# A change to a kernel

A Trainium2 kernel in Tile. Each change is traced through the code before it is run; then its result is given, and at the end why.

## The inputs

From the reference program:

~~~python
D_MODEL = 1024
BATCH = 1
SEQ = 1024
DEPTH = 2
N_MIXERS = 4
N_PER_MIXER = tuple((DEPTH - m + N_MIXERS - 1) // N_MIXERS for m in range(N_MIXERS))
PLE_DIM = 256
ROPE_THETA = 10000.0
EPS = 1e-6
Q_BLOCK = 128
D_FF = (-((-8 * D_MODEL) // 3) + 255) // 256 * 256
GLA_HEADS = 4
GLA_DK = D_MODEL // 2
GLA_DV = D_MODEL
GLA_HK = GLA_DK // GLA_HEADS
GLA_HV = GLA_DV // GLA_HEADS
GLA_RANK = 16
GLA_TAU = 16.0
GLA_CHUNK = 64
GLA_IN = 2 * GLA_DK + 2 * GLA_DV + 2 * GLA_RANK
DIFF_HEAD_DIM = 64
DIFF_HEADS = D_MODEL // (2 * DIFF_HEAD_DIM)
DIFF_IN = 3 * D_MODEL
SSD_D_INNER = 2 * D_MODEL
SSD_HEAD_DIM = 64
SSD_HEADS = SSD_D_INNER // SSD_HEAD_DIM
SSD_GROUPS = 8
SSD_STATE = 128
SSD_CONV = 5
SSD_CHUNK = 128
SSD_CONV_DIM = SSD_D_INNER + 2 * SSD_GROUPS * SSD_STATE
SSD_IN = SSD_D_INNER + SSD_CONV_DIM + 2 * SSD_HEADS
DIL_PAIRS = ((128, 1), (512, 4), (2048, 16))
DIL_GROUPS = len(DIL_PAIRS)
DIL_HEADS = 16
DIL_HEAD_DIM = 64
DIL_IN = 3 * DIL_GROUPS * DIL_WIDTH
~~~

The reference program's inputs, by name, type and shape:

~~~text
x: float32 [1, 1024, 1024]
p: float32 [2, 1, 1024, 256]
norm_mix: float32 [2, 1024]
norm_ffn: float32 [2, 1024]
ffn_w_in: float32 [2, 1024, 5632]
ffn_w_out: float32 [2, 2816, 1024]
ple_norm: float32 [2, 1024]
ple_w_gate: float32 [2, 1024, 1024]
ple_w_proj: float32 [2, 256, 1024]
gla_w_in: float32 [1, 1024, 3104]
gla_w_gate_f: float32 [1, 16, 512]
gla_b_gate_f: float32 [1, 512]
gla_w_gate_b: float32 [1, 16, 512]
gla_b_gate_b: float32 [1, 512]
gla_g_out: float32 [1, 256]
gla_w_out: float32 [1, 1024, 1024]
diff_w_in: float32 [1, 1024, 3072]
diff_g_q: float32 [1, 2, 64]
diff_g_k: float32 [1, 2, 64]
diff_lam_q1: float32 [1, 64]
diff_lam_k1: float32 [1, 64]
diff_lam_q2: float32 [1, 64]
diff_lam_k2: float32 [1, 64]
diff_g_sub: float32 [1, 128]
diff_w_out: float32 [1, 1024, 1024]
ssd_w_in: float32 [0, 1024, 6208]
ssd_conv_w: float32 [0, 5, 4096]
ssd_conv_b: float32 [0, 4096]
ssd_dt_bias_f: float32 [0, 32]
ssd_a_log_f: float32 [0, 32]
ssd_dt_bias_b: float32 [0, 32]
ssd_a_log_b: float32 [0, 32]
ssd_d: float32 [0, 32]
ssd_g_norm: float32 [0, 2048]
ssd_w_out: float32 [0, 2048, 1024]
dil_w_in: float32 [0, 1024, 9216]
dil_g_q: float32 [0, 3, 64]
dil_g_k: float32 [0, 3, 64]
dil_w_out: float32 [0, 1024, 1024]
~~~

## The kernel

This version passes the check below. Parts that the changes do not touch are left out, as marked.

~~~python
import itertools
import math
from contextlib import ExitStack
import concourse.bass as bass
import concourse.tile as tile
from concourse import mybir
from concourse._compat import with_exitstack
F32 = mybir.dt.float32
F32R = mybir.dt.float32r
U32 = mybir.dt.uint32
AF = mybir.ActivationFunctionType
ALU = mybir.AluOpType
AX = mybir.AxisListType
PSUM = bass.MemoryType.PSUM
DRAM = bass.MemoryType.DRAM
P = 128
S = 1024
D = 1024
KT = D // P
NT = S // P
DFF = 2816
NJ = DFF // P
NG = NJ // 2
EPS = 1e-6
GH = 4
GDV = 256
CH = 64
NC = S // CH
TAU = 16.0
Q_SCALE = 128 ** -0.5
PACE = 3.1
DH = 8
LAMBDA_INIT = 0.8 - 0.6 * math.exp(-0.3)
ATT_SCALE = 64 ** -0.5
ALL = slice(None)
def f32(ap):
    return ap.bitcast(F32)
def sl(i, n=P):
    return slice(i * n, (i + 1) * n)
def both(pair, *idx):
    return pair[0][idx], pair[1][idx]
@with_exitstack
# ... lines 43 to 52 left out
):
# ... lines 54 to 56 left out
    const = ctx.enter_context(tc.tile_pool(name="const", bufs=1))
    praw = ctx.enter_context(tc.tile_pool(name="praw", bufs=4))
    pw = ctx.enter_context(tc.tile_pool(name="pw", bufs=6))
    ph = ctx.enter_context(tc.tile_pool(name="ph", bufs=8))
    tiny = ctx.enter_context(tc.tile_pool(name="tiny", bufs=4))
    psA = ctx.enter_context(tc.tile_pool(name="psA", bufs=2, space=PSUM))
    psB = ctx.enter_context(tc.tile_pool(name="psB", bufs=4, space=PSUM))
    dram = ctx.enter_context(tc.tile_pool(name="dram", bufs=1, space=DRAM))
    ident = const.tile([P, P], F32, name="ident")
    nc.sync.dma_start(ident, c_ident)
    identr = const.tile([P, P], F32R, name="identr")
    nc.vector.tensor_copy(identr, ident)
    mhalf = const.tile([P, 8], F32, name="mhalf")
    nc.vector.memset(mhalf, -0.5)
    def ptA(name):
        return psA.tile([P, 2, 512], F32, tag="A", name=name)
    def ptB(name):
        return psB.tile([P, 512], F32, tag="B", name=name)
    def ht(name, shape=None):
        return ph.tile([P] + (shape or [D]), F32, tag="h", name=name)
    def rawt(name, shape=None):
        return praw.tile([P] + (shape or [D]), F32, tag="raw", name=name)
    def open_pool(name, side="left"):
        return tc.alloc_tile_pool(name=name, bufs=1, side=side, reuse_waits="tile")
    def hi_lo(src, hi, lo, lo_eng=None):
        nc.scalar.copy(hi, src)
        (lo_eng or nc.vector).tensor_tensor(lo, src, f32(hi), ALU.subtract)
    def load_w(fill, shape, name, pool=None, tag="w", bufs=6, lo_eng=None):
        raw = rawt(name + "_raw", shape)
        for dst, src in fill(raw):
            nc.sync.dma_start(dst, src)
        hi = (pool or pw).tile([P] + shape, F32R, tag=tag, name=name + "_hi", bufs=bufs)
        lo = (pool or pw).tile([P] + shape, F32R, tag=tag, name=name + "_lo", bufs=bufs)
        hi_lo(raw, hi, lo, lo_eng or nc.gpsimd)
        return hi, lo
    def w_cols(w, k0, nk, c0, ncol):
        return w[k0 * P:(k0 + nk) * P, c0:c0 + ncol].rearrange("(k p) f -> p k f", p=P)
    def load_cols(w, k0, nk, c0, ncol, name):
        return load_w(lambda r: [(r, w_cols(w, k0, nk, c0, ncol))], [nk, ncol], name)
    def mm3(ps, lhs, rhs, start, stop):
        (lh, ll), (rh, rl) = lhs, rhs
        nc.tensor.matmul(ps, lh, rl, start=start, stop=False)
        nc.tensor.matmul(ps, ll, rh, start=False, stop=False)
        nc.tensor.matmul(ps, lh, rh, start=False, stop=stop)
    def rstd_of(ss, n, scale, name):
        r = tiny.tile([P, n], F32, tag=f"rstd{n}", name=name)
        nc.gpsimd.tensor_scalar(r, ss, scale, EPS, ALU.mult, ALU.add)
        nc.gpsimd.tensor_tensor(r, r, mhalf[:, :n], op=ALU.pow)
        return r
    def load_g(row, name):
        g = const.tile([P, D], F32, tag="grow", name=name)
        nc.sync.dma_start(g, row.partition_broadcast(P))
        return g
    def transpose_t(xn, hi, lo, name):
        for j in range(2):
            ps = ptB(f"{name}_tp{j}").rearrange("p (k t) -> p k t", t=P)
            for i in range(4):
                nc.tensor.transpose(ps[:, i, :], xn[:, sl(j * 4 + i)], ident)
            hi_lo(ps, hi[:, sl(j, 4), :], lo[:, sl(j, 4), :])
    def norm_t(h, g, hilo, name):
        xn = rawt(name + "_xn")
        ss = tiny.tile([P, 1], F32, tag="ss", name=name + "_ss")
        nc.scalar.activation(xn, h, AF.Square, accum_out=ss)
        r = rstd_of(ss, 1, 1.0 / D, name + "_r")
        nc.vector.scalar_tensor_tensor(xn, h, r, g, ALU.mult, ALU.mult)
        transpose_t(xn, hilo[0], hilo[1], name)
    def half_tiles(pool, half, name):
        return tuple(pool.tile([P, KT, 512], F32R, tag=f"x{half}{i}", name=f"{name}{half}{i}") for i in range(2))
    def hx_t(hx, t):
        return both(hx[t // 4], ALL, ALL, sl(t % 4))
    def hx_kt(hx, k, t):
        return both(hx[t // 4], ALL, k, sl(t % 4))
    def hx_k(hx, k, half):
        return both(hx[half], ALL, k)
    def dump(i, h):
        if dbg is not None:
            for t in range(NT):
                nc.sync.dma_start(dbg[i, sl(t), :], h[t])
    def gla(hx, hx_pool, norm_half):
        w_in, w_out = gla_w_in[0], gla_w_out[0]
        pool = open_pool("gla")
        mf = pool.tile([P, P], F32, name="mf")
        nc.sync.dma_start(mf, c_mask)
        reset = pool.tile([P, 512], F32, name="reset")
        nc.vector.memset(reset, 1.0)
        nc.vector.memset(reset.rearrange("p (c i) -> p c i", i=P)[:, :, 0:1], 0.0)
        scores = pool.tile([P, NT, P], F32, name="scores")
        ob = pool.tile([P, NT, GDV], F32, name="ob")
        wg = pool.tile([64, 512], F32, name="wg")
# ... lines 146 to 148 left out
        bg = const.tile([P, 2, GH], F32, name="bg")
        nc.sync.dma_start(bg[:, 0, :], gla_b_gate_f[0].rearrange("(h p) -> p h", p=P))
        nc.sync.dma_start(bg[:, 1, :], gla_b_gate_b[0].rearrange("(h p) -> p h", p=P))
        gout = pool.tile([P, GDV], F32, name="gout")
        nc.sync.dma_start(gout, gla_g_out[0].partition_broadcast(P))
        rs = const.tile([P, GH, NT], F32, name="rs")
        o_dram = dram.tile([S, D], F32, name="o_dram")
        r_dram = dram.tile([S, D], F32, name="r_dram")
        zT = pool.tile([64, S], F32, name="zT")
# ... lines 158 to 161 left out
        wz = tuple(pw.tile([P, KT, 64], F32R, tag="w", name=f"wz{i}") for i in range(2))
        hi_lo(zraw, wz[0], wz[1], nc.gpsimd)
        for half in range(2):
# ... lines 165 to 170 left out
        class W:
            def __init__(self, c0, ncol, name):
                self.c0, self.ncol, self.name = c0, ncol, name
                self.nk = 1024 // ncol
                self.raw, self.pair = {}, {}
            def load(self):
                for i in range(KT // self.nk):
                    self.raw[i] = rawt(f"{self.name}_raw{i}", [self.nk, self.ncol])
                    nc.sync.dma_start(self.raw[i], w_cols(w_in, i * self.nk, self.nk, self.c0, self.ncol))
            def split(self, i):
                pair = tuple(pw.tile([P, self.nk, self.ncol], F32R, tag="w", name=f"{self.name}_{i}{j}") for j in range(2))
                raw = self.raw.pop(i)
                nc.scalar.copy(pair[0], raw)
                for c in (sl(0, self.nk // 2), sl(1, self.nk // 2)):
                    nc.gpsimd.tensor_tensor(pair[1][:, c], raw[:, c], f32(pair[0][:, c]), ALU.subtract)
                self.pair[i] = pair
            def parts(self):
                return range(KT // self.nk)
            def at(self, k):
                return both(self.pair[k // self.nk], ALL, k % self.nk)
        def trans_proj(w, dst, key, nm):
            t = ht(nm + "T", [2, 512])
            dst[key] = t.rearrange("p a b -> p (a b)")
            ps = ptA(nm + "ps")
            for half in range(2):
                for k in range(KT):
                    mm3(ps[:, half, :], w.at(k), hx_k(hx, k, half), k == 0, k == KT - 1)
                    yield 0.65
            nc.scalar.copy(t, ps)
        def tok_proj(w, emit, nm):
            for g in range(NT - 2, -1, -2):
                ps = ptA(nm + f"ps{g}").rearrange("p a (b f) -> p (a b) f", f=GDV)
                for i in (1, 0):
                    for k in range(KT):
                        mm3(ps[:, i, :], hx_kt(hx, k, g + i), w.at(k), k == 0, k == KT - 1)
                        if k % 2:
                            yield 0.65
                emit(g, ps[:, 0:2, :])
        def v_out(h):
            def emit(t, ps):
                v = pool.tile([P, 2, GDV], F32, tag="v", name=f"v{h}_{t}", bufs=7)
                nc.scalar.copy(v, ps)
                vt[h, t], vt[h, t + 1] = v[:, 0, :], v[:, 1, :]
            return emit
        def r_out(h):
            def emit(t, ps):
                r = pool.tile([P, 2, GDV], F32, tag="r", name=f"r{h}_{t}", bufs=2)
                nc.scalar.copy(r, ps)
                nc.sync.dma_start(r_dram[t * P:(t + 2) * P, sl(h, GDV)].rearrange("(b p) f -> p b f", p=P), r)
            return emit
# ... lines 221 to 248 left out
        def gates(h, d):
            B = ht(f"B{h}_{d}")
# ... lines 251 to 279 left out
            m = pool.tile([P, 3, NT], F32, tag="mid", name=f"mid{h}_{d}", bufs=4)
# ... lines 281 to 288 left out
        st = {}
        cur = {}
        def prep(h, d, t):
# ... lines 292 to 294 left out
            ex = pool.tile([P, 2, P], F32, tag="ex", name="ex" + nm, bufs=2)
# ... lines 296 to 299 left out
            qk = tuple(pool.tile([P, 2, P], F32R, tag=f"qk{i}", name=f"qk{i}{nm}", bufs=3) for i in range(2))
            hi_lo(ex, qk[0], qk[1])
            vv = tuple(pool.tile([P, GDV], F32R, tag=f"vv{i}", name=f"vv{i}{nm}", bufs=2) for i in range(2))
            st["x", h, d, t] = (ex, qk, vv)
        def score(h, d, t):
# ... lines 305 to 308 left out
            ku = tuple(pool.tile([P, P], F32R, tag=f"ku{i}", name=f"ku{i}{nm}", bufs=2) for i in range(2))
# ... lines 310 to 316 left out
            else:
                nc.vector.copy_predicated(scores[:, t, :], mf.bitcast(U32), sp[:, :P])
                pT = tuple(pool.tile([P, P], F32R, tag=f"p{i}", name=f"p{i}{nm}", bufs=2) for i in range(2))
                hi_lo(scores[:, t, :], pT[0], pT[1])
                st["p", h, d, t] = pT
        def update(h, d, t, last):
# ... lines 323 to 331 left out
            w = pool.tile([P, GDV], F32, tag="wst", name="wst" + nm, bufs=2)
# ... lines 333 to 337 left out
            s2 = tuple(pool.tile([P, GDV], F32R, tag=f"s{i}", name=f"s{i}{nm}", bufs=2) for i in range(2))
# ... lines 339 to 341 left out
        def output(h, d, t):
# ... lines 343 to 355 left out
            o = pool.tile([P, GDV], F32, tag="o", name="o" + nm, bufs=2)
# ... lines 357 to 362 left out
            nc.sync.dma_start(o_dram[sl(t), sl(h, GDV)], o)
        def run(gen):
            for _ in gen:
                pass
# ... lines 367 to 374 left out
        def pump(amount):
            nonlocal due
            due += amount
            while due > 0:
                c = next(filler, None)
                if c is None:
                    return
                due -= c
        E = mybir.EngineType
# ... lines 384 to 422 left out
        def gate_t(t):
            o, r = rawt(f"go{t}o", [GH, GDV]), rawt(f"go{t}r", [GH, GDV])
            nc.sync.dma_start(o.rearrange("p a b -> p (a b)"), o_dram[sl(t), :])
            nc.sync.dma_start(r.rearrange("p a b -> p (a b)"), r_dram[sl(t), :])
            nc.scalar.activation(r, r, AF.Silu)
            for h in range(GH):
                nc.vector.scalar_tensor_tensor(o[:, h, :], o[:, h, :], rs[:, h, t:t + 1], r[:, h, :], ALU.mult, ALU.mult)
            return o.rearrange("p a b -> p (a b)")
        return hs, out_tiles(hs, wo, gate_t, "go"), pool
    def out_tiles(hs, wo, source, nm):
        src, pair = {}, {}
        for i in range(NT + 2):
            if i < NT:
                src[i] = source(i)
            if 1 <= i <= NT:
                pair[i - 1] = tuple(pw.tile([P, KT, P], F32R, tag="w", name=f"{nm}t{i}{j}") for j in range(2))
# ... lines 439 to 448 left out
    def ffn(layer, hs, hx, hx_pool):
        w_in, w_out = ffn_w_in[layer], ffn_w_out[layer]
        left = open_pool(f"ffn{layer}")
        acts, wos = {}, {}
        def in_proj(j):
            nm = f"f{layer}_{j}"
            ws = [load_cols(w_in, 0, KT, c + j * P, P, f"{nm}w{i}") for i, c in enumerate((0, DFF))]
            pair = tuple(left.tile([P, S], F32R, tag="act", name=f"{nm}a{i}", bufs=6) for i in range(2))
            wos[j] = load_w(lambda r: [(r, w_out[sl(j), :])], [D], nm + "o", left, "wo", 4)
            sil = left.tile([P, 2, 512], F32, tag="sil", name=nm + "sil", bufs=2)
            pss = []
            for w in ws:
                ps = ptA(nm + "ps")
                for half in range(2):
                    for k in range(KT):
                        mm3(ps[:, half, :], both(w, ALL, k), hx_k(hx, k, half), k == 0, k == KT - 1)
                pss.append(ps)
            for half in range(2):
                nc.scalar.activation(sil[:, half, :], pss[0][:, half, :], AF.Silu)
                nc.vector.tensor_tensor(sil[:, half, :], sil[:, half, :], pss[1][:, half, :], ALU.mult)
                hi_lo(sil[:, half, :], pair[0][:, sl(half, 512)], pair[1][:, sl(half, 512)])
            acts[j] = pair
        def out_tile(g, t):
            for n in range(2):
                ps = ptB(f"f{layer}o{g}_{t}_{n}")
                cs = sl(n, 512)
                for i, j in enumerate((2 * g, 2 * g + 1)):
                    mm3(ps, both(acts[j], ALL, sl(t)), both(wos[j], ALL, cs), i == 0, i == 1)
                nc.vector.tensor_tensor(hs[t][:, cs], hs[t][:, cs], ps, ALU.add)
        for j in range(NJ):
            in_proj(j)
            if j >= 2 and j % 2 == 0:
                for t in range(NT):
                    out_tile(j // 2 - 1, t)
        hx_pool.release()
        def tiles():
            for t in range(NT):
                out_tile(NG - 1, t)
                yield t
        return tiles(), left
    def ple_weights(layer):
        right = open_pool(f"plew{layer}", "right")
        wgt = [load_w(lambda r, k=k: [(r, ple_w_gate[layer][sl(k), :])], [D], f"pg{layer}{k}", right, f"pg{k}", 2)
               for k in range(KT)]
        wpr = [load_w(lambda r, k=k: [(r, ple_w_proj[layer][sl(k), :])], [D], f"pp{layer}{k}") for k in range(2)]
        return right, wgt, wpr
    def ple_norm_t(layer, h, g, t, scr):
        nm = f"pn{layer}{t}"
        pair = tuple(scr.tile([P, KT, P], F32R, tag=f"pn{i}", name=f"{nm}{i}", bufs=2) for i in range(2))
        norm_t(h, g, pair, nm)
        pt = scr.tile([P, 256], F32, tag="pt", name=nm + "pt", bufs=2)
        nc.sync.dma_start(pt, p[layer, 0][sl(t), :])
        ps = ptB(nm + "pps")
        for i in range(2):
            nc.tensor.transpose(ps[:, sl(i)], pt[:, sl(i)], ident)
        pp = tuple(scr.tile([P, 256], F32R, tag=f"pp{i}", name=f"{nm}pp{i}", bufs=2) for i in range(2))
        hi_lo(ps[:, 0:256], pp[0], pp[1])
        return pair, pp
    def ple_t(layer, h, t, normed, wgt, wpr, scr):
        nm = f"pl{layer}{t}"
        pair, pp = normed
        sig = scr.tile([P, 2, 512], F32, tag="sig", name=nm + "sig")
        ps = ptA(nm + "g")
        for n in range(2):
            for k in range(KT):
                mm3(ps[:, n, :], both(pair, ALL, k), both(wgt[k], ALL, sl(n, 512)), k == 0, k == KT - 1)
            nc.scalar.activation(sig[:, n, :], ps[:, n, :], AF.Sigmoid)
        for n in range(2):
            pps = ptB(f"{nm}p{n}")
            for k in range(2):
                mm3(pps, both(pp, ALL, sl(k)), both(wpr[k], ALL, sl(n, 512)), k == 0, k == 1)
            nc.vector.tensor_tensor(sig[:, n, :], sig[:, n, :], pps, ALU.mult)
            nc.vector.tensor_tensor(h[:, sl(n, 512)], h[:, sl(n, 512)], sig[:, n, :], ALU.add)
    def diff(hx, close_hx, h_dram):
        w_in, w_out = diff_w_in[0], diff_w_out[0]
        pool = open_pool("diff")
        o_dram = dram.tile([S, D], F32, name="od_dram")
        gqk = pool.tile([P, 256], F32, name="gqk")
        nc.sync.dma_start(gqk[:, 0:128], diff_g_q[0].rearrange("a b -> (a b)").partition_broadcast(P))
        nc.sync.dma_start(gqk[:, 128:256], diff_g_k[0].rearrange("a b -> (a b)").partition_broadcast(P))
        nc.vector.tensor_scalar(gqk[:, 0:128], gqk[:, 0:128], ATT_SCALE, None, ALU.mult)
        gsub = pool.tile([P, P], F32, name="gsub")
        nc.sync.dma_start(gsub, diff_g_sub[0].partition_broadcast(P))
        nc.vector.tensor_scalar(gsub, gsub, 1.0 - LAMBDA_INIT, None, ALU.mult)
        lam = rawt("lam", [6, 64])
        for i, a in enumerate((diff_lam_q1, diff_lam_q2, diff_lam_k1, diff_lam_k2)):
            nc.sync.dma_start(lam[:, i, :], a[0].partition_broadcast(P))
        nc.vector.tensor_tensor(lam[:, 4:6, :], lam[:, 0:2, :], lam[:, 2:4, :], ALU.mult)
        ls = const.tile([P, 2], F32, name="ls")
        nc.vector.tensor_reduce(ls, lam[:, 4:6, :], AX.X, ALU.add)
        nc.scalar.activation(ls, ls, AF.Exp)
        neglam = const.tile([P, 1], F32, name="neglam")
        nc.vector.tensor_tensor(neglam, ls[:, 1:2], ls[:, 0:1], ALU.subtract)
        nc.vector.tensor_scalar(neglam, neglam, -LAMBDA_INIT, None, ALU.add)
        N = DH * NT
        wq, wv, kst, qs, vs, st = {}, {}, {}, {}, {}, {}
        raws = {}
        g4 = lambda z: z.rearrange("p (g d) -> p g d", d=64)
        sw = lambda z: z.rearrange("p (g s d) -> p g s d", s=2, d=32)
        def load_raw(hh, i):
            if hh >= DH:
                return
            if i < 2:
                r = rawt(f"dqk{hh}{i}_raw", [4, 256])
                nc.sync.dma_start(r[:, :, 0:P], w_cols(w_in, 4 * i, 4, hh * P, P))
                nc.sync.dma_start(r[:, :, P:256], w_cols(w_in, 4 * i, 4, D + hh * P, P))
            else:
                r = rawt(f"dv{hh}_raw", [KT, P])
                nc.sync.dma_start(r, w_cols(w_in, 0, KT, 2 * D + hh * P, P))
            raws[hh, i] = r
        def split_hi(hh, i):
            if hh >= DH:
                return
            shape = [KT, P] if i == 2 else [4, 256]
            src, tag = (ph, "h") if i == 0 and hh % 2 == 0 else (pw, "w")
            pair = tuple(src.tile([P] + shape, F32R, tag=tag, name=f"dw{hh}{i}{j}") for j in range(2))
            wq[hh, i] = pair
            nc.scalar.copy(pair[0], raws[hh, i])
        def split_lo(hh, i, eng, part=None):
            if hh >= DH:
                return
            pair, raw = wq[hh, i], raws[hh, i]
            c = ALL if part is None else sl(part, raw.shape[1] // 2)
            eng.tensor_tensor(pair[1][:, c], raw[:, c], f32(pair[0][:, c]), ALU.subtract)
        def att_s(i):
            h, t = divmod(i, NT)
            pss = []
            for c in range(2):
                ps = ptA(f"da{h}_{t}s{c}")
                for n in range(2):
                    for s in range(2):
                        nc.tensor.matmul(ps[:, n, :], qs[i][:, c, :], kst[h][:, 2 * c + s, sl(n, 512)],
                                         start=s == 0, stop=s == 1)
                pss.append(ps)
            mx = tiny.tile([P, 2], F32, tag="mx", name=f"da{i}mx")
            l = tiny.tile([P, 2], F32, tag="l", name=f"da{i}l")
            st["s", i] = (pss, mx, l, [])
        def att_max(i):
            pss, mx, l, es = st["s", i]
            for c in range(2):
                nc.vector.tensor_reduce(mx[:, c:c + 1], pss[c], AX.XY, ALU.max, negate=True)
        def att_exp(i, c):
            pss, mx, l, es = st["s", i]
            e = ph.tile([P, 2, 512], F32, tag="h", name=f"da{i}e{c}")
            nc.scalar.activation(e, pss[c], AF.Exp, bias=mx[:, c:c + 1], accum_out=l[:, c:c + 1])
            es.append(e)
        def att_coef(i):
            pss, mx, l, es = st["s", i]
            r = tiny.tile([P, 2], F32, tag="rl", name=f"da{i}r")
            nc.vector.reciprocal(r, l)
            cf = tiny.tile([P, 1], F32, tag="cf", name=f"da{i}cf")
            nc.vector.scalar_tensor_tensor(cf, l[:, 0:1], neglam, r[:, 1:2], ALU.mult, ALU.mult)
            st["c", i] = (r, cf)
        def att_d(i):
            es = st.pop(("s", i))[3]
            r, cf = st.pop(("c", i))
            nc.vector.scalar_tensor_tensor(es[0], es[1], cf, es[0], ALU.mult, ALU.add)
            st["d", i] = (es[0].rearrange("p a b -> p (a b)"), r)
        def att_t(i):
            e, r = st.pop(("d", i))
            pss = []
            for j in range(2):
                ps = ptB(f"da{i // NT}_{i % NT}_tp{j}").rearrange("p (k t) -> p k t", t=P)
                for k in range(4):
                    nc.tensor.transpose(ps[:, k, :], e[:, sl(j * 4 + k)], ident)
                pss.append(ps)
            dt = tuple(ph.tile([P, KT, P], F32R, tag="h", name=f"da{i}dt{j}") for j in range(2))
            st["t", i] = (pss, dt, r)
        def att_hi(i, j):
            pss, dt, r = st["t", i]
            nc.scalar.copy(dt[0][:, sl(j, 4), :], pss[j])
        def att_lo(i, j):
            pss, dt, r = st["t", i]
            nc.vector.tensor_tensor(dt[1][:, sl(j, 4), :], pss[j], f32(dt[0][:, sl(j, 4), :]), ALU.subtract)
        def att_v(i):
            h, t = divmod(i, NT)
            pss, (dh, dl), r = st.pop(("t", i))
            v = [vs[h * NT + k] for k in range(KT)]
            av = ptB(f"da{h}_{t}av")
            for k in range(KT):
                nc.tensor.matmul(av[:, 0:256], dh[:, k, :], v[k], start=k == 0, stop=k == KT - 1)
                if k < KT - 1:
                    nc.tensor.matmul(av[:, 0:P], dl[:, k, :], v[k][:, 0, :], start=False, stop=False)
                if k == KT - 2:
                    nc.tensor.matmul(av[:, 0:P], dl[:, k + 1, :], v[k + 1][:, 0, :], start=False, stop=False)
            st["v", i] = (av, r)
        def att_o(i):
            av, r = st.pop(("v", i))
            o = pool.tile([P, P], F32, tag="o", name=f"da{i}o", bufs=2)
            nc.scalar.activation(o, av[:, 0:P], AF.Copy, scale=r[:, 0:1])
            nc.vector.scalar_tensor_tensor(o, av[:, P:256], r[:, 0:1], o, ALU.mult, ALU.add)
            ss = tiny.tile([P, 1], F32, tag="ss", name=f"da{i}ss")
            nc.scalar.activation(av[:, 384:512], o, AF.Square, accum_out=ss)
            st["o", i] = (o, rstd_of(ss, 1, 1.0 / P, f"da{i}rr"))
        def att_out(i):
            h, t = divmod(i, NT)
            o, rr = st.pop(("o", i))
            nc.vector.scalar_tensor_tensor(o, o, rr, gsub, ALU.mult, ALU.mult)
            nc.sync.dma_start(o_dram[sl(t), sl(h)], o)
        def pr_mm(u):
            h, t = divmod(u, NT)
            ps = ptB(f"dp{h}_{t}")
            for k in range(KT):
                mm3(ps[:, 0:256], hx_kt(hx, k, t), both(wq[h, k // 4], ALL, k % 4), k == 0, k == KT - 1)
            for k in range(KT):
                mm3(ps[:, 256:384], hx_kt(hx, k, t), both(wq[h, 2], ALL, k), k == 0, k == KT - 1)
            tmp = rawt(f"dp{u}tmp", [4, 256])
            rope = pool.tile([P, 2, 64], F32, tag="rope", name=f"rope{u}", bufs=2)
            nc.sync.dma_start(rope, c_rope[t])
            vs[u] = pool.tile([P, 2, P], F32R, tag="v", name=f"dv{u}", bufs=17)
            st["p", u] = (ps, tmp, rope)
        def pr_sq(u):
            ps, tmp, rope = st["p", u]
            nc.scalar.activation(tmp[:, 0, :], ps[:, 0:256], AF.Square)
        def pr_r(u):
            ps, tmp, rope = st["p", u]
            ss = tiny.tile([P, 4], F32, tag="ss4", name=f"dp{u}ss")
            nc.vector.tensor_reduce(ss, g4(tmp[:, 0, :]), AX.X, ALU.add)
            st["r", u] = rstd_of(ss, 4, 1.0 / 64, f"dp{u}r")
        def pr_vhi(u):
            nc.scalar.copy(vs[u][:, 0, :], st["p", u][0][:, 256:384])
        def pr_n(u):
            ps, tmp, rope = st["p", u]
            r = st.pop(("r", u))
            nc.vector.tensor_tensor(g4(tmp[:, 1, :]), g4(ps[:, 0:256]), r.unsqueeze(2).broadcast_to([P, 4, 64]), ALU.mult)
            nc.vector.tensor_tensor(vs[u][:, 1, :], ps[:, 256:384], f32(vs[u][:, 0, :]), ALU.subtract)
        def pr_rope(u):
            ps, tmp, rope = st["p", u]
            qk, a, b = tmp[:, 1, :], tmp[:, 2, :], tmp[:, 3, :]
            nc.gpsimd.tensor_tensor(qk, qk, gqk, ALU.mult)
            nc.gpsimd.tensor_tensor(g4(a), g4(qk), rope[:, 0:1, :].broadcast_to([P, 4, 64]), ALU.mult)
            for s in range(2):
                nc.gpsimd.tensor_tensor(sw(b)[:, :, s, :], sw(qk)[:, :, 1 - s, :],
                                        rope[:, 1:2, sl(s, 32)].broadcast_to([P, 4, 32]), ALU.mult)
        def pr_add(u):
            tmp = st["p", u][1]
            nc.vector.tensor_tensor(tmp[:, 2, :], tmp[:, 2, :], tmp[:, 3, :], ALU.add)
        def pr_hl(u):
            a = st.pop(("p", u))[1][:, 2, :]
            hl = pool.tile([P, 4, 192], F32R, tag="hl", name=f"hl{u}", bufs=1)
            nc.scalar.copy(hl[:, :, 0:64], g4(a))
            nc.gpsimd.tensor_tensor(hl[:, :, 64:128], g4(a), f32(hl[:, :, 0:64]), ALU.subtract)
            nc.gpsimd.tensor_copy(hl[:, 2:4, 128:192], f32(hl[:, 2:4, 0:64]))
            st["hl", u] = hl
        def pr_t(u):
            h, t = divmod(u, NT)
            hl = st.pop(("hl", u))
            if t == 0:
                kst[h] = pool.tile([P, 4, S], F32R, tag="kst", name=f"kst{h}", bufs=2)
            tp = ptB(f"dp{h}_{t}tk").bitcast(F32R).rearrange("p (c t) -> p c t", t=P)
            for c in range(2):
                for s in range(2):
                    nc.tensor.transpose(tp[:, 2 * c + s, :], hl[:, 2 + c, s * 64:s * 64 + P], identr)
            nc.scalar.copy(kst[h][:, :, sl(t)], f32(tp))
            tp = ptB(f"dp{h}_{t}tq").bitcast(F32R).rearrange("p (c t) -> p c t", t=P)
            for c in range(2):
                nc.tensor.transpose(tp[:, c, :], hl[:, c, 0:P], identr)
            qs[u] = pool.tile([P, 2, P], F32R, tag="q", name=f"dq{u}", bufs=9)
            nc.scalar.copy(qs[u], f32(tp[:, 0:2, :]))
        def step(i):
            cur, pa, ppa = (0 <= j < N for j in (i, i - 1, i - 2))
            u, pu = i + 9, i + 8
            has_u, has_pu = u < N, 0 <= pu < N
            hh, ut = divmod(u, NT)
            if has_u and ut == 2:
                load_raw(hh + 1, 0)
            if has_u and ut == 5:
                load_raw(hh + 1, 1)
            if has_u and ut == 6:
                load_raw(hh + 1, 2)
            if cur:
                att_s(i)
            if ppa:
                att_o(i - 2)
            if cur:
                att_max(i)
            if pa:
                att_t(i - 1)
                att_hi(i - 1, 0)
            if cur:
                att_exp(i, 0)
            if has_pu:
                pr_add(pu)
                pr_hl(pu)
            if pa:
                att_lo(i - 1, 0)
                att_hi(i - 1, 1)
            if cur:
                att_exp(i, 1)
            if pa:
                att_lo(i - 1, 1)
            if ppa:
                att_out(i - 2)
            if has_u:
                pr_mm(u)
            if cur:
                att_coef(i)
            if has_u:
                pr_sq(u)
                pr_r(u)
            if cur:
                att_d(i)
            if has_u:
                pr_vhi(u)
                pr_n(u)
                pr_rope(u)
            if has_pu:
                pr_t(pu)
            if pa:
                att_v(i - 1)
            if has_u and ut == 5:
                split_hi(hh + 1, 0)
                split_lo(hh + 1, 0, nc.gpsimd, 0)
            if has_u and ut == 6:
                split_lo(hh + 1, 0, nc.gpsimd, 1)
            if has_u and ut == 7:
                split_hi(hh + 1, 1)
                split_lo(hh + 1, 1, nc.vector)
                split_hi(hh + 1, 2)
                split_lo(hh + 1, 2, nc.gpsimd)
        for j in range(3):
            load_raw(0, j)
            split_hi(0, j)
            split_lo(0, j, nc.gpsimd)
        E = mybir.EngineType
        with tc.manual_schedule(engines={E.PE, E.DVE, E.Activation, E.Pool}):
            for i in range(-9, N + 2):
                step(i)
        close_hx[1]()
        pool.release()
        close_hx[0]()
        pool = open_pool("diffo")
        wo = [load_w(lambda r, k=k: [(r, w_out[sl(k), :])], [D], f"dwo{k}", pool, f"wo{k}", 2,
                     nc.vector if k % 2 else nc.gpsimd) for k in range(KT)]
        hs = []
        for t in range(NT):
            h = ht(f"h2_{t}")
            nc.sync.dma_start(h, h_dram[sl(t), :])
            hs.append(h)
        def load_o(t):
            o = rawt(f"do{t}")
            nc.sync.dma_start(o, o_dram[sl(t), :])
            return o
        return hs, out_tiles(hs, wo, load_o, "do"), pool
    hx_pool = open_pool("hxg", "right")
    hx = [half_tiles(hx_pool, i, "hxg") for i in range(2)]
    g = load_g(norm_mix[0], "gm0")
    xs = []
    for t in range(NT):
        xt = ht(f"x{t}")
        nc.sync.dma_start(xt, x[sl(t), :])
        xs.append(xt)
    def norm_half(half):
        for t in range(4 * half, 4 * half + 4):
            norm_t(xs[t], g, hx_t(hx, t), f"nx{t}")
    hs, tiles, left = gla(hx, hx_pool, norm_half)
    h_dram = dram.tile([S, D], F32, name="h_dram")
    for layer in range(2):
        hx_pool = open_pool(f"hxf{layer}", "right")
        hx = [half_tiles(hx_pool, i, f"hxf{layer}") for i in range(2)]
        g = load_g(norm_ffn[layer], f"gf{layer}")
        for t in tiles:
            norm_t(hs[t], g, hx_t(hx, t), f"nf{layer}{t}")
        dump(3 * layer, hs)
        left.release()
        tiles, left = ffn(layer, hs, hx, hx_pool)
        g = load_g(ple_norm[layer], f"gp{layer}")
        wright, wgt, wpr = ple_weights(layer)
        for t in tiles:
            pass
        dump(3 * layer + 1, hs)
        left.release()
# ... lines 821 to 824 left out
        if layer == 0:
            g2 = scr.tile([P, D], F32, name="g2")
            nc.sync.dma_start(g2, norm_mix[1].partition_broadcast(P))
        normed = {}
        for t in range(NT + 1):
            if t < NT:
                normed[t] = ple_norm_t(layer, hs[t], g, t, scr)
            if t >= 1:
                u = t - 1
                ple_t(layer, hs[u], u, normed[u], wgt, wpr, scr)
                dst = h_dram if layer == 0 else out
                nc.sync.dma_start(dst[sl(u), :], hs[u])
                if layer == 0 and u < 4:
                    norm_t(hs[u], g2, both(hx0, ALL, ALL, sl(u)), f"nd{u}")
        dump(3 * layer + 2, hs)
# ... lines 840 to 849 left out
_INS = ['x', 'p', 'norm_mix', 'norm_ffn', 'ffn_w_in', 'ffn_w_out', 'ple_norm', 'ple_w_gate', 'ple_w_proj',
# ... lines 851 to 853 left out
_OUTS = [((1, 1024, 1024), 'float32')]
# ... lines 855 to 861 left out
    rope = np.stack([np.concatenate([cos, cos], 1), np.concatenate([-sin, sin], 1)], 1)
    rope = rope.reshape(NT, P, 2, 64)
# ... lines 864 to 868 left out
def kernel(**inputs):
# ... lines 870 to 878 left out
    for name, a in given.items():
        arrays[f"in_{name}_dram"] = a
        args.append(nc.dram_tensor(f"in_{name}_dram", a.shape, _mybir.dt.from_np(a.dtype), kind="ExternalInput").ap())
    for i, (shape, dtype) in enumerate(_OUTS):
        dt = _mybir.dt.from_np(_np.dtype(dtype))
        args.append(nc.dram_tensor(f"out_{i}_dram", shape, dt, kind="ExternalOutput").ap())
# ... lines 885 to 889 left out
~~~

## The check

Each version is built for the chip and then run in the instruction-level simulator with its race detector on. The run must end, and the outputs must be finite and agree with the reference within bounds. A version can fail by a data race, a semaphore race, a deadlock, NaN or inf, wrong values, a read of memory that it has not written, or a refusal by the build. The simulator fills memory that was never written with NaN and refuses most reads of bytes that still belong to an earlier tile. Tile gives a tile its slot at its first write; tiles of one tag take their slots in the order in which the code first writes them, while other ready work may be reordered; a deadlock over slots is found when the kernel is built.

## Change 1, to the kernel above

~~~diff
--- before.py
+++ after.py
@@ -523,11 +523,11 @@
         w_in, w_out = diff_w_in[0], diff_w_out[0]
         pool = open_pool("diff")
         o_dram = dram.tile([S, D], F32, name="od_dram")
-        gqk = pool.tile([P, 256], F32, name="gqk")
+        gd = const.tile([P, D], F32, tag="grow", name="gd")
+        gqk, gsub = gd[:, 0:256], gd[:, 256:384]
         nc.sync.dma_start(gqk[:, 0:128], diff_g_q[0].rearrange("a b -> (a b)").partition_broadcast(P))
         nc.sync.dma_start(gqk[:, 128:256], diff_g_k[0].rearrange("a b -> (a b)").partition_broadcast(P))
         nc.vector.tensor_scalar(gqk[:, 0:128], gqk[:, 0:128], ATT_SCALE, None, ALU.mult)
-        gsub = pool.tile([P, P], F32, name="gsub")
         nc.sync.dma_start(gsub, diff_g_sub[0].partition_broadcast(P))
         nc.vector.tensor_scalar(gsub, gsub, 1.0 - LAMBDA_INIT, None, ALU.mult)
         lam = rawt("lam", [6, 64])
@@ -543,33 +543,67 @@
         N = DH * NT
         wq, wv, kst, qs, vs, st = {}, {}, {}, {}, {}, {}
         raws = {}
+        v_dram = dram.tile([S, D], F32, name="v_dram")
         g4 = lambda z: z.rearrange("p (g d) -> p g d", d=64)
         sw = lambda z: z.rearrange("p (g s d) -> p g s d", s=2, d=32)
+        def v_load(b, i):
+            if b < 4:
+                raws["v", b, i] = r = rawt(f"dwv{b}{i}_raw", [4, 256])
+                nc.sync.dma_start(r, w_cols(w_in, 4 * i, 4, 2 * D + b * 256, 256))
+        def v_split(b, i):
+            if b >= 4:
+                return
+            raw = raws.pop(("v", b, i))
+            wv[b, i] = tuple(ht(f"dwv{b}{i}{j}", [4, 256]) for j in range(2))
+            hi, lo = (w.bitcast(F32R) for w in wv[b, i])
+            nc.scalar.copy(hi, raw)
+            nc.gpsimd.tensor_tensor(lo, raw, f32(hi), ALU.subtract)
+        def values():
+            for b in range(4):
+                for half in range(2):
+                    ps = ptA(f"dv{b}{half}").rearrange("p a (b f) -> p (a b) f", f=256)
+                    for i in range(4):
+                        for k in range(KT):
+                            w = tuple(w.bitcast(F32R)[:, k % 4] for w in wv[b, k // 4])
+                            mm3(ps[:, i, :], hx_kt(hx, k, 4 * half + i), w, k == 0, k == KT - 1)
+                        if half == 0 and i == 0:
+                            v_load(b + 1, 0)
+                        if i == 2:
+                            v_split(b + 1, half)
+                            if half == 0:
+                                v_load(b + 1, 1)
+                        if i < 3:
+                            yield
+                    v = pw.tile([P, 4, 256], F32, tag="w", name=f"dvo{b}{half}")
+                    nc.scalar.copy(v, ps)
+                    nc.sync.dma_start(v_dram[half * 512:(half + 1) * 512, sl(b, 256)]
+                                      .rearrange("(k p) f -> p k f", p=P), v)
+                    yield
+        def load_v(h):
+            if h < DH:
+                raws["h", h] = r = rawt(f"dv{h}_raw", [NT, P])
+                nc.sync.dma_start(r, v_dram[:, sl(h)].rearrange("(k p) f -> p k f", p=P))
+        def split_v(h):
+            if h < DH:
+                raw = raws.pop(("h", h))
+                vs[h] = tuple(pw.tile([P, NT, P], F32R, tag="w", name=f"dv{h}{j}") for j in range(2))
+                hi_lo(raw, vs[h][0], vs[h][1], nc.gpsimd)
         def load_raw(hh, i):
-            if hh >= DH:
-                return
-            if i < 2:
-                r = rawt(f"dqk{hh}{i}_raw", [4, 256])
+            if hh < DH:
+                raws[hh, i] = r = rawt(f"dqk{hh}{i}_raw", [4, 256])
                 nc.sync.dma_start(r[:, :, 0:P], w_cols(w_in, 4 * i, 4, hh * P, P))
                 nc.sync.dma_start(r[:, :, P:256], w_cols(w_in, 4 * i, 4, D + hh * P, P))
-            else:
-                r = rawt(f"dv{hh}_raw", [KT, P])
-                nc.sync.dma_start(r, w_cols(w_in, 0, KT, 2 * D + hh * P, P))
-            raws[hh, i] = r
         def split_hi(hh, i):
-            if hh >= DH:
-                return
-            shape = [KT, P] if i == 2 else [4, 256]
-            src, tag = (ph, "h") if i == 0 and hh % 2 == 0 else (pw, "w")
-            pair = tuple(src.tile([P] + shape, F32R, tag=tag, name=f"dw{hh}{i}{j}") for j in range(2))
-            wq[hh, i] = pair
-            nc.scalar.copy(pair[0], raws[hh, i])
+            if hh < DH:
+                src, tag = (ph, "h") if hh % 2 else (pw, "w")
+                pair = tuple(src.tile([P, 4, 256], F32R, tag=tag, name=f"dw{hh}{i}{j}") for j in range(2))
+                wq[hh, i] = pair
+                nc.scalar.copy(pair[0], raws[hh, i])
         def split_lo(hh, i, eng, part=None):
-            if hh >= DH:
-                return
-            pair, raw = wq[hh, i], raws[hh, i]
-            c = ALL if part is None else sl(part, raw.shape[1] // 2)
-            eng.tensor_tensor(pair[1][:, c], raw[:, c], f32(pair[0][:, c]), ALU.subtract)
+            if hh < DH:
+                pair, raw = wq[hh, i], raws[hh, i]
+                c = ALL if part is None else sl(part, 2)
+                eng.tensor_tensor(pair[1][:, c], raw[:, c], f32(pair[0][:, c]), ALU.subtract)
         def att_s(i):
             h, t = divmod(i, NT)
             pss = []
@@ -594,7 +628,7 @@
             es.append(e)
         def att_coef(i):
             pss, mx, l, es = st["s", i]
-            r = tiny.tile([P, 2], F32, tag="rl", name=f"da{i}r")
+            r = tiny.tile([P, 2], F32, tag="rl", name=f"da{i}r", bufs=6)
             nc.vector.reciprocal(r, l)
             cf = tiny.tile([P, 1], F32, tag="cf", name=f"da{i}cf")
             nc.vector.scalar_tensor_tensor(cf, l[:, 0:1], neglam, r[:, 1:2], ALU.mult, ALU.mult)
@@ -603,59 +637,66 @@
             es = st.pop(("s", i))[3]
             r, cf = st.pop(("c", i))
             nc.vector.scalar_tensor_tensor(es[0], es[1], cf, es[0], ALU.mult, ALU.add)
-            st["d", i] = (es[0].rearrange("p a b -> p (a b)"), r)
+            st["d", i] = es[0].rearrange("p a b -> p (a b)")
+            st["l", i] = r
         def att_t(i):
-            e, r = st.pop(("d", i))
+            e = st.pop(("d", i))
             pss = []
             for j in range(2):
                 ps = ptB(f"da{i // NT}_{i % NT}_tp{j}").rearrange("p (k t) -> p k t", t=P)
                 for k in range(4):
                     nc.tensor.transpose(ps[:, k, :], e[:, sl(j * 4 + k)], ident)
                 pss.append(ps)
-            dt = tuple(ph.tile([P, KT, P], F32R, tag="h", name=f"da{i}dt{j}") for j in range(2))
-            st["t", i] = (pss, dt, r)
+            if i % 2 == 0:
+                st["dt"] = tuple(pool.tile([P, KT, 2, P], F32R, tag=f"dt{j}", name=f"da{i}dt{j}") for j in range(2))
+            st["t", i] = (pss, st["dt"])
         def att_hi(i, j):
-            pss, dt, r = st["t", i]
-            nc.scalar.copy(dt[0][:, sl(j, 4), :], pss[j])
+            pss, dt = st["t", i]
+            nc.scalar.copy(dt[0][:, sl(j, 4), i % 2, :], pss[j])
         def att_lo(i, j):
-            pss, dt, r = st["t", i]
-            nc.vector.tensor_tensor(dt[1][:, sl(j, 4), :], pss[j], f32(dt[0][:, sl(j, 4), :]), ALU.subtract)
+            pss, dt = st["t", i]
+            nc.vector.tensor_tensor(dt[1][:, sl(j, 4), i % 2, :], pss[j], f32(dt[0][:, sl(j, 4), i % 2, :]), ALU.subtract)
         def att_v(i):
-            h, t = divmod(i, NT)
-            pss, (dh, dl), r = st.pop(("t", i))
-            v = [vs[h * NT + k] for k in range(KT)]
-            av = ptB(f"da{h}_{t}av")
+            h = i // NT
+            st.pop(("t", i - 1))
+            dt = st.pop(("t", i))[1]
+            av = ptB(f"da{h}_{i % NT}av")
             for k in range(KT):
-                nc.tensor.matmul(av[:, 0:256], dh[:, k, :], v[k], start=k == 0, stop=k == KT - 1)
-                if k < KT - 1:
-                    nc.tensor.matmul(av[:, 0:P], dl[:, k, :], v[k][:, 0, :], start=False, stop=False)
-                if k == KT - 2:
-                    nc.tensor.matmul(av[:, 0:P], dl[:, k + 1, :], v[k + 1][:, 0, :], start=False, stop=False)
-            st["v", i] = (av, r)
-        def att_o(i):
-            av, r = st.pop(("v", i))
-            o = pool.tile([P, P], F32, tag="o", name=f"da{i}o", bufs=2)
-            nc.scalar.activation(o, av[:, 0:P], AF.Copy, scale=r[:, 0:1])
-            nc.vector.scalar_tensor_tensor(o, av[:, P:256], r[:, 0:1], o, ALU.mult, ALU.add)
-            ss = tiny.tile([P, 1], F32, tag="ss", name=f"da{i}ss")
-            nc.scalar.activation(av[:, 384:512], o, AF.Square, accum_out=ss)
-            st["o", i] = (o, rstd_of(ss, 1, 1.0 / P, f"da{i}rr"))
+                mm3(av[:, 0:256], both(vs[h], ALL, k), tuple(z[:, k].rearrange("p a t -> p (a t)") for z in dt),
+                    k == 0, k == KT - 1)
+            st["v", i] = av
+        def att_oc(i):
+            oT = pool.tile([P, 256], F32, tag="oT", name=f"da{i}oT")
+            nc.scalar.copy(oT, st.pop(("v", i))[:, 0:256])
+            st["oT", i] = oT
+        def att_ot(i):
+            oT = st.pop(("oT", i))
+            ps = ptB(f"da{i // NT}_{i % NT}_ob").rearrange("p (a t) -> p a t", t=P)
+            for j in range(2):
+                nc.tensor.transpose(ps[:, j, :], oT[:, sl(j)], ident)
+            ss = tiny.tile([P, 2], F32, tag="ss2", name=f"da{i}ss")
+            for j in range(2):
+                nc.scalar.activation(ps[:, 2 + j, :], ps[:, j, :], AF.Square, scale=st["l", i - 1 + j][:, 0:1],
+                                     accum_out=ss[:, j:j + 1])
+            rr = rstd_of(ss, 2, 1.0 / P, f"da{i}rr")
+            for j in range(2):
+                nc.gpsimd.tensor_tensor(rr[:, j:j + 1], rr[:, j:j + 1], st.pop(("l", i - 1 + j))[:, 0:1], ALU.mult)
+            st["o", i] = (ps, rr)
         def att_out(i):
             h, t = divmod(i, NT)
-            o, rr = st.pop(("o", i))
-            nc.vector.scalar_tensor_tensor(o, o, rr, gsub, ALU.mult, ALU.mult)
-            nc.sync.dma_start(o_dram[sl(t), sl(h)], o)
+            ps, rr = st.pop(("o", i))
+            o = pool.tile([P, 2, P], F32, tag="o", name=f"da{i}o", bufs=1)
+            for j in range(2):
+                nc.vector.scalar_tensor_tensor(o[:, j, :], ps[:, j, :], rr[:, j:j + 1], gsub, ALU.mult, ALU.mult)
+            nc.sync.dma_start(o_dram[(t - 1) * P:(t + 1) * P, sl(h)].rearrange("(j p) f -> p j f", p=P), o)
         def pr_mm(u):
             h, t = divmod(u, NT)
             ps = ptB(f"dp{h}_{t}")
             for k in range(KT):
                 mm3(ps[:, 0:256], hx_kt(hx, k, t), both(wq[h, k // 4], ALL, k % 4), k == 0, k == KT - 1)
-            for k in range(KT):
-                mm3(ps[:, 256:384], hx_kt(hx, k, t), both(wq[h, 2], ALL, k), k == 0, k == KT - 1)
             tmp = rawt(f"dp{u}tmp", [4, 256])
             rope = pool.tile([P, 2, 64], F32, tag="rope", name=f"rope{u}", bufs=2)
             nc.sync.dma_start(rope, c_rope[t])
-            vs[u] = pool.tile([P, 2, P], F32R, tag="v", name=f"dv{u}", bufs=17)
             st["p", u] = (ps, tmp, rope)
         def pr_sq(u):
             ps, tmp, rope = st["p", u]
@@ -665,13 +706,10 @@
             ss = tiny.tile([P, 4], F32, tag="ss4", name=f"dp{u}ss")
             nc.vector.tensor_reduce(ss, g4(tmp[:, 0, :]), AX.X, ALU.add)
             st["r", u] = rstd_of(ss, 4, 1.0 / 64, f"dp{u}r")
-        def pr_vhi(u):
-            nc.scalar.copy(vs[u][:, 0, :], st["p", u][0][:, 256:384])
         def pr_n(u):
             ps, tmp, rope = st["p", u]
             r = st.pop(("r", u))
             nc.vector.tensor_tensor(g4(tmp[:, 1, :]), g4(ps[:, 0:256]), r.unsqueeze(2).broadcast_to([P, 4, 64]), ALU.mult)
-            nc.vector.tensor_tensor(vs[u][:, 1, :], ps[:, 256:384], f32(vs[u][:, 0, :]), ALU.subtract)
         def pr_rope(u):
             ps, tmp, rope = st["p", u]
             qk, a, b = tmp[:, 1, :], tmp[:, 2, :], tmp[:, 3, :]
@@ -680,46 +718,50 @@
             for s in range(2):
                 nc.gpsimd.tensor_tensor(sw(b)[:, :, s, :], sw(qk)[:, :, 1 - s, :],
                                         rope[:, 1:2, sl(s, 32)].broadcast_to([P, 4, 32]), ALU.mult)
-        def pr_add(u):
-            tmp = st["p", u][1]
-            nc.vector.tensor_tensor(tmp[:, 2, :], tmp[:, 2, :], tmp[:, 3, :], ALU.add)
+            nc.gpsimd.tensor_tensor(a, a, b, ALU.add)
         def pr_hl(u):
             a = st.pop(("p", u))[1][:, 2, :]
-            hl = pool.tile([P, 4, 192], F32R, tag="hl", name=f"hl{u}", bufs=1)
-            nc.scalar.copy(hl[:, :, 0:64], g4(a))
-            nc.gpsimd.tensor_tensor(hl[:, :, 64:128], g4(a), f32(hl[:, :, 0:64]), ALU.subtract)
-            nc.gpsimd.tensor_copy(hl[:, 2:4, 128:192], f32(hl[:, 2:4, 0:64]))
-            st["hl", u] = hl
+            hl = pool.tile([P, 640], F32R, tag="hl", name=f"hl{u}", bufs=2)
+            qq = hl[:, 0:256].rearrange("p (c d) -> p c d", d=128)
+            kk = hl[:, 256:640].rearrange("p (c d) -> p c d", d=192)
+            nc.scalar.copy(qq[:, :, 0:64], g4(a)[:, 0:2, :])
+            nc.scalar.copy(kk[:, :, 0:64], g4(a)[:, 2:4, :])
+            nc.gpsimd.tensor_tensor(qq[:, :, 64:128], g4(a)[:, 0:2, :], f32(qq[:, :, 0:64]), ALU.subtract)
+            nc.gpsimd.tensor_tensor(kk[:, :, 64:128], g4(a)[:, 2:4, :], f32(kk[:, :, 0:64]), ALU.subtract)
+            nc.scalar.copy(kk[:, :, 128:192], g4(a)[:, 2:4, :])
+            st["hl", u] = (qq, kk)
         def pr_t(u):
             h, t = divmod(u, NT)
-            hl = st.pop(("hl", u))
+            qq, kk = st.pop(("hl", u))
             if t == 0:
                 kst[h] = pool.tile([P, 4, S], F32R, tag="kst", name=f"kst{h}", bufs=2)
             tp = ptB(f"dp{h}_{t}tk").bitcast(F32R).rearrange("p (c t) -> p c t", t=P)
             for c in range(2):
                 for s in range(2):
-                    nc.tensor.transpose(tp[:, 2 * c + s, :], hl[:, 2 + c, s * 64:s * 64 + P], identr)
+                    nc.tensor.transpose(tp[:, 2 * c + s, :], kk[:, c, s * 64:s * 64 + P], identr)
             nc.scalar.copy(kst[h][:, :, sl(t)], f32(tp))
             tp = ptB(f"dp{h}_{t}tq").bitcast(F32R).rearrange("p (c t) -> p c t", t=P)
             for c in range(2):
-                nc.tensor.transpose(tp[:, c, :], hl[:, c, 0:P], identr)
+                nc.tensor.transpose(tp[:, c, :], qq[:, c, :], identr)
             qs[u] = pool.tile([P, 2, P], F32R, tag="q", name=f"dq{u}", bufs=9)
             nc.scalar.copy(qs[u], f32(tp[:, 0:2, :]))
         def step(i):
-            cur, pa, ppa = (0 <= j < N for j in (i, i - 1, i - 2))
-            u, pu = i + 9, i + 8
-            has_u, has_pu = u < N, 0 <= pu < N
+            cur, pa = (0 <= j < N for j in (i, i - 1))
+            av = pa and i % 2 == 0
+            ov = 0 <= i - 2 < N and i % 2 == 1
+            u, pu, pt = i + 10, i + 9, i + 8
+            has_u, has_pu, has_pt = (0 <= j < N for j in (u, pu, pt))
             hh, ut = divmod(u, NT)
             if has_u and ut == 2:
                 load_raw(hh + 1, 0)
-            if has_u and ut == 5:
+            if has_u and ut == 4:
                 load_raw(hh + 1, 1)
-            if has_u and ut == 6:
-                load_raw(hh + 1, 2)
+            if i >= -1 and i % NT == NT - 1:
+                load_v((i + 1) // NT)
             if cur:
                 att_s(i)
-            if ppa:
-                att_o(i - 2)
+            if ov:
+                att_oc(i - 2)
             if cur:
                 att_max(i)
             if pa:
@@ -728,7 +770,6 @@
             if cur:
                 att_exp(i, 0)
             if has_pu:
-                pr_add(pu)
                 pr_hl(pu)
             if pa:
                 att_lo(i - 1, 0)
@@ -737,10 +778,10 @@
                 att_exp(i, 1)
             if pa:
                 att_lo(i - 1, 1)
-            if ppa:
-                att_out(i - 2)
             if has_u:
                 pr_mm(u)
+            if ov:
+                att_ot(i - 2)
             if cur:
                 att_coef(i)
             if has_u:
@@ -749,30 +790,44 @@
             if cur:
                 att_d(i)
             if has_u:
-                pr_vhi(u)
                 pr_n(u)
                 pr_rope(u)
-            if has_pu:
-                pr_t(pu)
-            if pa:
+            if has_pt:
+                pr_t(pt)
+            if ov:
+                att_out(i - 2)
+            if av:
                 att_v(i - 1)
+            if i >= 0 and i % NT == 0:
+                split_v(i // NT)
             if has_u and ut == 5:
                 split_hi(hh + 1, 0)
                 split_lo(hh + 1, 0, nc.gpsimd, 0)
             if has_u and ut == 6:
                 split_lo(hh + 1, 0, nc.gpsimd, 1)
+                split_hi(hh + 1, 1)
+                split_lo(hh + 1, 1, nc.vector, 0)
             if has_u and ut == 7:
-                split_hi(hh + 1, 1)
-                split_lo(hh + 1, 1, nc.vector)
-                split_hi(hh + 1, 2)
-                split_lo(hh + 1, 2, nc.gpsimd)
-        for j in range(3):
+                split_lo(hh + 1, 1, nc.vector, 1)
+        for j in range(2):
+            v_load(0, j)
+            v_split(0, j)
+        for j in range(2):
             load_raw(0, j)
-            split_hi(0, j)
-            split_lo(0, j, nc.gpsimd)
         E = mybir.EngineType
         with tc.manual_schedule(engines={E.PE, E.DVE, E.Activation, E.Pool}):
-            for i in range(-9, N + 2):
+            gen = values()
+            for j in range(2):
+                next(gen)
+                split_hi(0, j)
+                split_lo(0, j, nc.vector)
+            for i in range(-10, 0):
+                step(i)
+                for j in range(3):
+                    next(gen, None)
+            for _ in gen:
+                pass
+            for i in range(0, N + 2):
                 step(i)
         close_hx[1]()
         pool.release()
~~~

### Trace

1. Hunks in order.
   - `gqk`, `gsub` move from pool "diff" into `gd`, a const tile of tag "grow" (4 KiB, one buffer).
   - `v_dram`, `v_load`, `v_split`, `values`, `load_v`, `split_v`: V is projected up front for 256 columns per block. This touches tags raw (4), h (8), w (6), A (2) and DRAM.
   - `split_hi` puts odd heads in "h" and even heads in "w".
   - Tag "rl" gets bufs=6, and `r` travels in `st["l", i]`.
   - `dt` becomes [P, KT, 2, P] in the pool, one buffer per tag. `att_v` runs once per pair with V stationary. `att_oc`, `att_ot`, `att_out` are new or rewritten.
   - `pr_mm` loses V, and `pr_add` becomes a gpsimd add in `pr_rope`. `hl` is [P, 640], bufs=2.
   - `step` now projects ten steps ahead, with a new driver loop around `values()`.

2. `gd`. Three DMAs fill columns 0:128, 128:256 and 256:384 before the in-place scalings. Readers use only those columns. The previous "grow" tile is the PLE gain, and `load_g` for layer 1 follows diff, so the one buffer turns over in order.

3. Generator count. Each b gives 2 × (3 + 1) = 8 yields, 32 in all. Two are taken before the steps and 3 × 10 = 30 in steps -10..-1, so all four blocks are emitted by i=0. `load_v(0)` is issued at i=-1 and reads columns 0:128. Block b=0 wrote those at yields 4 and 8. Later heads load after everything is emitted. Rows match: `v[:, i]` holds token tile 4*half+i, and the load uses `(k p)`.

4. PSUM in `values`. `ps[:, i, :]` puts two 256-column groups in one bank. The group for i=0 ends before i=1 starts. By the Trainium skill's PSUM page, a starting matmul clears written bits and not data, so the finished half stays. Steps below 0 take no "A" tile, so two slots suffice.

5. Tag "h" during the prologue: can eight slots deadlock? wv[b] takes 4 and wv[b+1] takes 4. Head 1 is odd and also takes 4 from "h". Yields after steps: -6 gives 17, -5 gives 20, -4 gives 23, -3 gives 26.
   - Step -5: wv[2] holds 4 and `split_hi(1, 0)` adds 2. Yield 19 then adds wv[3,0], making 8.
   - Step -4: `split_hi(1, 1)` wants a ninth slot. ACT waits until PE has read wv[2] for the last time, which is i=3 of b=2, half 1 (yield 24, after step -3). DVE waits behind it in `split_lo(1, 1, nc.vector, 0)`.

6. Can PE reach yield 24 without ACT or DVE passing that point?
   - Yields 21..23 write `dv21`. The other A slot held `dv20`, already copied at yield 20.
   - Step -3 has `pr_mm(7)`, which reads wq[0] and needs one B slot. dp6 is freed by `pr_sq(6)` and `pr_n(6)`, both ahead of the split in step -4.
   - `pr_t(5)` reads hl(5), which `pr_hl(5)` wrote early in step -4. tk4 and tq4 were copied by ACT in step -4 before the split, so dp7, tk5 and tq5 fit in four slots.
   - PE then runs i=3 and frees four slots. They go in code order to dw11_0, dw11_1 and the two tiles of wv[3,1]: 2+2+2+2 = 8. PE needs wv[3] only at yield 25 and wq[1] at step -2. The wait resolves, so no cycle.

7. Tag "raw", four slots. At -6 the live tiles are dqk10, v21, tmp3 and dqk11. `pr_hl(3)` frees tmp3 before tmp4's first write in `pr_sq`. After yield 17: dqk10, dqk11, tmp4, v30. Step -5 swaps tmp4 for tmp5. Yield 19 frees v30 before `v_load(3, 1)`. Step -4 frees tmp5, then dqk10. Steady state has dv, dqk0 and one or two tmp at ut=2. `split_v` frees dv before ut=4. This never needs a fifth.

8. Tag "w", six slots. wq[0] holds 4 until i=-3 beside the short-lived `dvo`. In steady state wq[2] holds 4 for i=4..13 and vs[0] holds 2 until `att_v(7)` in step 8. `split_v(1)` follows in that same step: 6. Tag "h" in steady state is 4 odd-head tiles plus at most 3 e tiles, since `att_t(i-1)` precedes `att_exp`.

9. Tag "B". Odd step: tp0, tp1, dp, ob, tk, tq. At tq only ob is still unreleased by earlier code, because `pr_n` precedes `pr_t`. Even step: tp0, tp1, dp, tk, tq, av, with av read by `att_oc` at the start of the next step, before new tp tiles. This stays within four.

10. Pipeline edges. `pr_mm(0)` is at -10, `pr_hl(0)` at -9, `pr_t(0)` at -8 and `pr_t(7)` at -1, before `att_s(0)`. hl has two live versions and two buffers. qs has at most 8 live of 9. kst[h+1] starts at step 8h, after kst[h-1]'s last read at 8h-1. The first pair: `att_t(0)` at 1, `att_t(1)` and `att_v(1)` at 2, `att_oc(1)` at 3. The last: `att_v(63)` at 64, output at 65, within `range(0, N + 2)`. `r(0)` lives from step 0 to 3, under six buffers.

11. Arithmetic of the pair. lhsT is V [key, dv] and rhs is dT [key, 2 × 128 queries], so av is [dv, 256 queries]. `mm3` gives vh·dl, vl·dh and vh·dh, one group over k. The transposes yield [query, dv]. Square with `scale=r` sums (o·r)². The rstd is then multiplied by r, so `ps*rr*gsub` equals the old normalized row. `k` is [hi, lo, hi] and q is [hi, lo], as before.

12. Legality. gpsimd touches only SBUF (`rr`, `r`, `tmp`, `hl`). `att_out` has one PSUM tensor. ACT writes fp32 to PSUM columns 256..511 of the ob bank, and Tile orders DVE and ACT on the same bank. `wv` is written through an F32R view and read through the same view.

13. Space per partition.
    - Old pool "diff": gqk 1024, gsub 512, o 1024, rope 1024, v 17408, hl 3072, kst 32768, q 9216 = 66048.
    - New pool: rope 1024, hl 5120, dt 16384, kst 32768, q 9216, oT 1024, o 1024 = 66560.
    - Others: raw 16384, w 24576, h 32768, hx 65536 and printed const 5376 = 144640.
    - tiny, ten tags at 32-byte padding (42 tiles): 1344.
    - Sum 212544 against about 208 KiB (about 212,800), leaving a few hundred bytes. Further const or tiny tiles may sit in omitted lines and cannot be counted. The printed total fits.

14. Weighing. No printed line gives a race, an unwritten read or a wrong value. The riskiest new access is the first write of dw11 in "h" at step -4, a ninth tile for eight slots. It is closed by PE reaching the last read of wv[2] through work whose inputs all precede the blocked ACT copy. The remaining doubt is the thin SBUF margin. The forecast is a pass.

Verdict before the run: it passes the check (chance of passing: 79 in 100).

### Result

The version passed the check.

## Why change 1 passed

A near version deadlocked:

~~~text
DeadlockException: Deadlock detected!
Tile gf1_20217 (needed by I-20218, InstDMACopy from kernel.py::108) is waiting for a slot of tag 'grow' of pool 'const' (bufs=1); all of that tag's slots are held by gd_11664.
Tile rope7_12739 (needed by I-12740, InstDMACopy from kernel.py::699) is waiting for a slot of tag 'rope' of pool 'diff' (bufs=2); all of that tag's slots are held by rope5_12460, rope6_12604.
Tile dp5tmp_12459 (needed by I-12462, InstActivation from kernel.py::703) is waiting for a slot of tag 'raw' of pool 'praw' (bufs=4); all of that tag's slots are held by dqk10_raw_12009, dqk11_raw_12288, dwv30_raw_12424, dwv31_raw_12426.
[cut]
~~~

From that version to this one:

~~~diff
--- before.py
+++ after.py
@@ -547,8 +547,6 @@
         g4 = lambda z: z.rearrange("p (g d) -> p g d", d=64)
         sw = lambda z: z.rearrange("p (g s d) -> p g s d", s=2, d=32)
-        def v_load(b):
-            if b >= 4:
-                return
-            for i in range(2):
+        def v_load(b, i):
+            if b < 4:
                 raws["v", b, i] = r = rawt(f"dwv{b}{i}_raw", [4, 256])
                 nc.sync.dma_start(r, w_cols(w_in, 4 * i, 4, 2 * D + b * 256, 256))
@@ -570,7 +568,9 @@
                             mm3(ps[:, i, :], hx_kt(hx, k, 4 * half + i), w, k == 0, k == KT - 1)
                         if half == 0 and i == 0:
-                            v_load(b + 1)
-                        if half == 0 and i > 1:
-                            v_split(b + 1, i - 2)
+                            v_load(b + 1, 0)
+                        if i == 2:
+                            v_split(b + 1, half)
+                            if half == 0:
+                                v_load(b + 1, 1)
                         if i < 3:
                             yield
@@ -810,6 +810,6 @@
             if has_u and ut == 7:
                 split_lo(hh + 1, 1, nc.vector, 1)
-        v_load(0)
         for j in range(2):
+            v_load(0, j)
             v_split(0, j)
         for j in range(2):
~~~

The tightest place is tag "raw" (bufs=4) in the prologue, around step -5. After yield 17 the code has opened `dqk10`, `dqk11`, `dp4tmp` and `dwv30`, which makes four. `pr_hl(4)` then releases `dp4tmp`, and `dp5tmp` takes its slot at `pr_sq(5)`. Only at yield 19 does `v_split(3, 0)` read `dwv30` for the last time, and only after it comes `v_load(b + 1, 1)`. So `dwv31` inherits the slot of `dwv30`.

The near version opened both halves at `half == 0 and i == 0`, yield 17. `dwv31` was then ahead of `dp5tmp` in the tag's order and took the slot that `dp4tmp` freed. The message shows this: `dp5tmp` waits for the Activation instruction while `dqk10_raw`, `dqk11_raw`, `dwv30_raw` and `dwv31_raw` hold all four. Under `manual_schedule` ACT keeps code order, so `pr_sq(5)` precedes both the copy that would start releasing `dwv30` (`v_split(3, 0)`) and `split_hi(1, 0)` for `dqk10`. Nothing behind it can free a slot. The waits on `rope7` and `gf1` fit as consequences: `rope5`, `rope6` and `gd` have readers behind the stall.

The rules are first-write slot order within a tag, from the stated check, and in-order issue, from the code.

On a chip. No chip run of this version is shown, and a pass in the simulator leaves that open.

The trace in hindsight. The forecast was right. Step 7 decided it: "Yield 19 frees v30 before `v_load(3, 1)`" is exactly the order that the near version lacked. The recounts agree: 32 yields, 17 after step -6, 66048 and 66560 bytes for the pool, 212544 in all. The pass settles the ninth "h" tile of steps 5 and 6 and the thin margin of step 13, whose total could not count any omitted const or tiny tiles. Step 14 named the "h" wait as the riskiest access, while the near run broke in "raw".

To carry over. When a generator's loads share a rotating tag with tiles of a manually ordered pipeline, list the live tiles at each yield. Check that every new load comes after the last read of the tile whose slot it needs, or that this read can still be reached without it, and that it does not take the last slot ahead of a tile that the in-order engine must write first.
